# One transformer layer: prompt and paged decode attention, gated branches, convolutional feed-forward

A Trainium2 kernel in Tile, and a series of changes to it. Each change is traced through the code, then its result is given.

`run` walks `self.slots`; each slot loads one block of weight columns, splits it into high and low F32R parts, multiplies it into a PSUM tile from `G`, and has an evac function consume the sums. Side work such as attention, paged decode, pooling and norms lives in generators in `self.chains`, which `advance` steps while the slots go by. Tiles come from tagged pools: `kp` has 4 slots of tag K, `tp` 11 of tag T, `bp` 11 of tag B, and `pt` 4 PSUM banks. Decode loads cache pages through `kp`, multiplies keys on GpSimd, and reduces them on the Vector engine. Tile derives semaphores from the traced reads and writes, but how far a chain has come at a given slot is set by the count of turns.

## The inputs

The reference program's inputs, by name, type and shape:

~~~text
x_prompt: float32 [1, 512, 1024]
x_sample: float32 [8, 1, 1024]
cache_k: float32 [1, 80, 128, 4, 128]
cache_v: float32 [1, 80, 128, 4, 128]
page_table: int32 [8, 8]
state_pool: float32 [1, 8, 15, 512]
state_conv: float32 [1, 8, 2, 5632]
norm1_g: float32 [1, 1024]
w_in: float32 [1, 1024, 6144]
a_vnorm_g: float32 [1, 512]
a_ws: float32 [1, 4, 128, 128]
a_bs: float32 [1, 4, 128]
b_qnorm_g: float32 [1, 64]
b_knorm_g: float32 [1, 64]
b_lq1: float32 [1, 64]
b_lk1: float32 [1, 64]
b_lq2: float32 [1, 64]
b_lk2: float32 [1, 64]
b_subln_g: float32 [1, 128]
c_w: float32 [1, 4, 128, 128]
c_scale: float32 [1, 512]
p_a: float32 [1, 512, 1024]
p_b: float32 [1, 512, 1024]
p_c: float32 [1, 512, 1024]
w_o: float32 [1, 1024, 1024]
norm2_g: float32 [1, 1024]
f_up: float32 [1, 1024, 5632]
f_conv_w: float32 [1, 3, 5632]
f_conv_b: float32 [1, 5632]
f_down: float32 [1, 2816, 1024]
~~~

## The kernel

This version passes the check below. Parts that the changes do not touch are left out, as marked.

~~~python
from contextlib import ExitStack
import concourse.bass as bass
import concourse.tile as tile
from concourse import mybir
from concourse.masks import make_identity
F32 = mybir.dt.float32
F32R = mybir.dt.float32r
BF16 = mybir.dt.bfloat16
I32 = mybir.dt.int32
AF = mybir.ActivationFunctionType
ALU = mybir.AluOpType
AX = mybir.AxisListType
PSUM = bass.MemoryType.PSUM
DRAM = bass.MemoryType.DRAM
P = 128
D = 1024
KD = D // P
SEQ = 512
NB = 8
NTOK = SEQ + NB
HALF = NTOK // 2
NT = SEQ // P
NH = 4
NPG = 8
N_POOL = 80
D_FF = 2816
NF = D_FF // P
WINS = (2, 4, 8, 16)
EPS = 1e-6
LAM_INIT = 0.2
QSCALE = 0.125
NEG = -1e30
C_U, C_VA, C_Q, C_K, C_V, C_Z = 0, 512, 1024, 1536, 2048, 2560
C_GA, C_GB, C_GC = 3072, 4096, 5120
F_GROUPS = (tuple(range(0, 8)), tuple(range(8, 16)), tuple(range(16, NF)))
def split2(ap):
    return ap.rearrange("p (a b) -> p a b", a=2)
class Layer:
    def __init__(self, ctx, tc, i, o):
        self.tc, self.nc, self.i, self.o = tc, tc.nc, i, o
        ep = ctx.enter_context
        self.cp = ep(tc.tile_pool(name="cp", bufs=1))
        self.hp = ep(tc.tile_pool(name="hp", bufs=1))
        self.bp = ep(tc.tile_pool(name="bp", bufs=11))
        self.kp = ep(tc.tile_pool(name="kp", bufs=4))
        self.tp = ep(tc.tile_pool(name="tp", bufs=11))
        self.sp = ep(tc.tile_pool(name="sp", bufs=24))
        self.wr = ep(tc.tile_pool(name="wr", bufs=3))
        self.ws = ep(tc.tile_pool(name="ws", bufs=2))
        self.pg = ep(tc.tile_pool(name="pg", bufs=2, space=PSUM))
        self.pt = ep(tc.tile_pool(name="pt", bufs=4, space=PSUM))
        self.dp = ep(tc.tile_pool(name="dp", bufs=1, space=DRAM))
        self.chains = []
        self.later = []
        self.raw = {}
        self.wsp = {}
    def B(self, name, dt=F32):
        return self.bp.tile([P, 4, NTOK], dt, tag="B", name=name)
    def T(self, name, dt=F32, n=528):
        return self.tp.tile([P, 528], dt, tag="T", name=name)[:, :n]
    def K(self, name, dt=F32):
        return self.kp.tile([P, 2, NTOK], dt, tag="K", name=name)
    def S(self, name, n=2, dt=F32):
        return self.sp.tile([P, 16], dt, tag="S", name=name)[:, :n]
    def G(self, name="g"):
        return self.pg.tile([P, 2, 512], F32, tag="g", name=name)
    def TP(self, name="t"):
        return self.pt.tile([P, 512], F32, tag="t", name=name)
    def C(self, name, shape, dt=F32):
        return self.cp.tile(shape, dt, tag=name, name=name)
    def stt(self, out, in0, s, in1, op0, op1):
        self.nc.vector.scalar_tensor_tensor(out=out, in0=in0, scalar=s, in1=in1, op0=op0, op1=op1)
    def split(self, hi, lo, src, pool=False):
        self.nc.scalar.copy(hi, src)
        (self.nc.gpsimd if pool else self.nc.vector).tensor_tensor(out=lo, in0=src, in1=hi, op=ALU.subtract)
    def rsqrt(self, ss, scale, nm):
        nc = self.nc
        n, f = ss.shape
        x = self.S(f"rx_{nm}", f)[0:n]
        y = self.S(f"ry_{nm}", f)[0:n]
        t = self.S(f"rt_{nm}", f)[0:n]
        nc.vector.tensor_scalar(out=x, in0=ss, scalar1=scale, scalar2=EPS, op0=ALU.mult, op1=ALU.add)
        yi = y.bitcast(I32)
        nc.vector.tensor_scalar(out=yi, in0=x.bitcast(I32), scalar1=1, scalar2=None, op0=ALU.arith_shift_right)
        nc.vector.tensor_scalar(out=yi, in0=yi, scalar1=-1.0, scalar2=1597463007.0, op0=ALU.mult, op1=ALU.add)
        for _ in range(3):
            self.stt(t, y, -0.5, y, ALU.mult, ALU.mult)
            nc.vector.tensor_tensor(out=t, in0=t, in1=x, op=ALU.mult)
            self.stt(y, t, 1.5, y, ALU.add, ALU.mult)
        return y
    def diag(self, r, n, nm):
        dg = self.T(f"dg{nm}", n=P)
        self.nc.vector.tensor_scalar(
            out=dg[0:n, 0:n], in0=self.ident[0:n, 0:n], scalar1=r, scalar2=None, op0=ALU.mult
        )
        return dg[0:n, 0:n]
    def row(self, dst, dg, n):
        self.nc.tensor.matmul(dst, self.ones[0:n, :], dg, start=True, stop=True)
    def w_load(self, n):
        if n >= len(self.slots):
            return
        nm, src, nk = self.slots[n][:3]
        raw = self.wr.tile([P, KD, P], F32, tag="wr", name=f"wr_{nm}")[:, :nk]
        self.nc.sync.dma_start(raw, src.rearrange("(k p) c -> p k c", p=P))
        self.raw[n] = raw
    def w_split(self, n):
        if n >= len(self.slots):
            return
        nm, _, nk = self.slots[n][:3]
        raw = self.raw.pop(n)
        hi = self.ws.tile([P, KD, P], F32R, tag="wh", name=f"wh_{nm}")[:, :nk]
        lo = self.ws.tile([P, KD, P], F32R, tag="wl", name=f"wl_{nm}")[:, :nk]
        self.split(hi, lo, raw)
        self.wsp[n] = (hi, lo)
    def advance(self, n=None):
        todo = self.turn if n is None else self.turn[:n]
        self.turn = self.turn[len(todo):]
        for g in todo:
            if next(g, self) is self:
                self.chains.remove(g)
    def start(self, *gens):
        self.chains += gens
        self.turn += gens
    def run_slot(self, n):
        nm, _, nk, xs, evac, before = self.slots[n]
        nc = self.nc
        self.turn = list(self.chains)
        later, self.later = self.later, []
        for fn in later:
            fn()
        self.long = nk > 4
        self.w_split(n + 1)
        self.w_load(n + 3)
        if before:
            before()
        xs = xs()
        ps = self.G(f"g_{nm}")
        wh, wl = self.wsp.pop(n)
        per = -(-len(self.turn) // max(1, nk - 1))
        for k, (xh, xl) in enumerate(xs):
            h, l = wh[:, k], wl[:, k]
# ... lines 142 to 151 left out
    def consts(self):
        nc, c = self.nc, self.C
        self.ident = c("ident", [P, P])
        make_identity(nc, self.ident)
        self.ones = c("ones", [P, P])
        nc.gpsimd.memset(self.ones, 1.0)
    def consts2(self):
        nc, c, i = self.nc, self.C, self.i
        self.identb = c("identb", [P, P], BF16)
        nc.gpsimd.tensor_copy(self.identb, self.ident)
        self.maskb = c("maskb", [P, P], BF16)
        nc.gpsimd.memset(self.maskb, 0.0)
        nc.gpsimd.affine_select(
            out=self.maskb, in_=self.maskb, compare_op=ALU.is_ge, fill=NEG, base=0,
            pattern=[[-1, P]], channel_multiplier=1,
        )
        self.pair = c("pair", [64, 32])
        nc.gpsimd.memset(self.pair, 1.0)
        for base, cm, st in ((0, 1, -2), (1, -1, 2)):
            nc.gpsimd.affine_select(
                out=self.pair, in_=self.pair, compare_op=ALU.is_ge, fill=0.0, base=base,
                pattern=[[st, 32]], channel_multiplier=cm,
            )
        self.sel = c("sel", [120, 4, NB])
# ... lines 176 to 301 left out
    def state_copies(self):
        nc, i, o = self.nc, self.i, self.o
        nc.scalar.dma_start(o["new_pool_sample"][0, :, 0:14, :], i["state_pool"][0, :, 1:15, :])
        nc.scalar.dma_start(o["new_conv_sample"][0, :, 0, :], i["state_conv"][0, :, 1, :])
    def begin(self):
# ... lines 307 to 350 left out
        H = self.hp.tile([P, KD, NTOK], F32R, tag="Hh", name="Hh"), self.hp.tile([P, KD, NTOK], F32R, tag="Hl", name="Hl")
# ... lines 352 to 355 left out
        self.xscr = self.dp.tile([P, KD, NTOK], F32, name="xscr")
        def save():
            for a in range(2):
                nc.sync.dma_start(self.xscr[:, 4 * a:4 * a + 4, :], xT[a])
        self.later.append(save)
        self.hx = [(H[0][:, k], H[1][:, k]) for k in range(KD)]
    def evac_raw(self, nm, j):
        def fn(pv):
            if j == 0:
                setattr(self, nm, self.B(nm))
            self.nc.scalar.copy(split2(getattr(self, nm)[:, j]), pv)
        return fn
    def to_tok(self, z, t, nm):
        n = P if t < NT else NB
        tp = self.TP(f"t_{nm}{t}")
        for h in range(NH):
            self.nc.tensor.transpose(tp[0:n, h * P:(h + 1) * P], z[:, h, t * P:t * P + n], self.ident)
        return tp[0:n], n
    def qk_norm(self, nm, t):
        nc, o = self.nc, self.o
        isq = nm == "q"
        gB = self.qkg[:, 0 if isq else 1]
        tp, n = self.to_tok(self.zq if isq else self.zk, t, nm)
        h3 = lambda a: a.rearrange("p (c d) -> p c d", d=64)
        zn = self.T(f"{nm}n{t}", n=512)[0:n]
        nc.scalar.activation(zn, tp, AF.Square)
        ss = self.S(f"ss{nm}{t}", 8)[0:n]
        nc.vector.tensor_reduce(out=ss, in_=h3(zn), op=ALU.add, axis=AX.X)
        r = self.rsqrt(ss, 1.0 / 64, f"{nm}{t}")
        nc.vector.tensor_tensor(out=h3(zn), in0=h3(tp), in1=r.unsqueeze(2).to_broadcast([n, 8, 64]), op=ALU.mult)
        if t == NT or not isq:
            nc.vector.tensor_tensor(
                out=h3(zn), in0=h3(zn), in1=gB[0:n].unsqueeze(1).to_broadcast([n, 8, 64]), op=ALU.mult
            )
        yield
        if t == NT:
            scr = self.dp.tile([NB, 512], F32, name=f"{nm}scr")
            setattr(self, f"{nm}scr", scr)
            nc.sync.dma_start(scr, zn)
            if not isq:
                nc.sync.dma_start(o["new_k_sample"][0].rearrange("b o h e -> (b o) (h e)"), zn)
            return
        if not isq:
            nc.sync.dma_start(o["new_k_prompt"][0, 0].rearrange("t h e -> t (h e)")[t * P:(t + 1) * P], zn)
        bp = self.TP(f"b_{nm}{t}")
        for h in range(NH):
            nc.tensor.transpose(bp[:, h * P:(h + 1) * P], zn[:, h * P:(h + 1) * P], self.ident)
        if t == 0:
            setattr(self, f"{nm}T", self.B(f"{nm}T"))
        nc.scalar.activation(
            getattr(self, f"{nm}T")[:, :, t * P:(t + 1) * P], bp.rearrange("p (h t) -> p h t", h=NH), AF.Copy,
            scale=self.qg if isq else 1.0,
        )
    def v_tok(self, t):
        nc, o = self.nc, self.o
        if t == 0:
            self.vtok = self.B("vtok")
        tp, n = self.to_tok(self.zv, t, "v")
        if t < NT:
            dst = self.vtok[:, t, 0:512]
            nc.scalar.copy(dst, tp)
            yield
            nc.sync.dma_start(o["new_v_prompt"][0, 0].rearrange("t h e -> t (h e)")[t * P:(t + 1) * P], dst)
        else:
            dst = self.T("v_s", n=512)[0:NB]
            nc.scalar.copy(dst, tp)
            yield
            self.vscr = self.dp.tile([NB, 512], F32, name="vscr")
            nc.sync.dma_start(self.vscr, dst)
            nc.sync.dma_start(o["new_v_sample"][0].rearrange("b o h e -> (b o) (h e)"), dst)
    def attn(self, h, qis):
        nc = self.nc
        blocks = []
        st = [self.TP(f"s_a{h}{qis[0]}{c}") for c in range(2)]
        pt = [self.T(f"p{h}{qis[0]}{c}", n=512) for c in range(2)]
        o = 0
        for qi in qis:
            n, q0 = (qi + 1) * P, qi * P
            s = [t[:, o:o + n] for t in st]
            p = [t[:, o:o + n] for t in pt]
            o += n
            for c in range(2):
                c0 = 64 * c
                nc.tensor.matmul(
                    s[c], self.qT[c0:c0 + 64, h, q0:q0 + P], self.kT[c0:c0 + 64, h, 0:n], start=True, stop=False
                )
                nc.tensor.matmul(s[c][:, q0:n], self.identb, self.maskb, start=False, stop=True)
            mx = self.S(f"mx{h}{qi}")
            sm = self.S(f"sm{h}{qi}")
            for c in range(2):
                nc.vector.tensor_reduce(out=mx[:, c:c + 1], in_=s[c], op=ALU.max, axis=AX.X)
            nc.vector.tensor_scalar(out=mx, in0=mx, scalar1=-QSCALE, scalar2=None, op0=ALU.mult)
            for c in range(2):
                nc.scalar.activation(
                    p[c], s[c], AF.Exp, bias=mx[:, c:c + 1], scale=QSCALE, accum_out=sm[:, c:c + 1]
                )
            blocks.append((qi, n, p, sm))
        for qi, n, p, sm in blocks:
            nc.vector.reciprocal(sm, sm)
            nc.vector.tensor_scalar(out=sm[:, 1:2], in0=sm[:, 1:2], scalar1=self.nlam, scalar2=None, op0=ALU.mult)
            nc.vector.tensor_scalar(out=p[1], in0=p[1], scalar1=sm[:, 1:2], scalar2=None, op0=ALU.mult)
            self.stt(p[0], p[0], sm[:, 0:1], p[1], ALU.mult, ALU.add)
        yield
        tp = self.TP(f"t_a{h}{qis[0]}")
        wT = self.T(f"wT{h}{qis[0]}")
        c = 0
        for qi, n, p, sm in blocks:
            for b in range(qi + 1):
                nc.tensor.transpose(tp[:, c:c + P], p[0][:, b * P:(b + 1) * P], self.ident)
                c += P
        nc.scalar.copy(wT[:, 0:c], tp[:, 0:c])
        yield
        if qis[0] == 0:
            self.oT[h] = self.T(f"oT{h}", n=SEQ), self.S(f"oss{h}", NT)
        oT, oss = self.oT[h]
        op = self.TP(f"o_a{h}{qis[0]}")
        c = 0
        for m, (qi, n, p, sm) in enumerate(blocks):
            ov = op[:, m * P:(m + 1) * P]
            for b in range(qi + 1):
                nc.tensor.matmul(
                    ov, wT[:, c:c + P], self.vtok[:, b, h * P:(h + 1) * P], start=(b == 0), stop=(b == qi)
                )
                c += P
            ot = oT[:, qi * P:(qi + 1) * P]
            nc.scalar.activation(ot, ov, AF.Square, accum_out=oss[:, qi:qi + 1])
            nc.vector.tensor_copy(ot, ov)
        if qis[-1] < NT - 1:
            return
        r = self.rsqrt(oss, 1.0 / P, f"sub{h}")
        o4 = oT.rearrange("p (t e) -> p t e", t=NT)
        nc.vector.tensor_tensor(out=o4, in0=o4, in1=r.unsqueeze(2).to_broadcast([P, NT, P]), op=ALU.mult)
        yield
        tp = self.TP(f"t_o{h}")
        for t in range(NT):
            nc.tensor.transpose(tp[:, t * P:(t + 1) * P], o4[:, t], self.ident)
        if h == 0:
            self.ob = self.B("ob")
        nc.scalar.activation(self.ob[:, h, 0:SEQ], tp, AF.Copy, scale=self.sg)
    def kv_load(self, cache, b, u, nm):
        nc = self.nc
        t = self.K(f"{nm}{b}{u}").rearrange("p a b -> p (a b)")[:, 0:1024]
        for j in range(2):
            e = b * NPG + 2 * u + j
            r = nc.sync.value_load(self.ptab[0:1, e:e + 1], min_val=0, max_val=N_POOL - 1)
            nc.sync.dma_start(
                t[:, j * 512:(j + 1) * 512], cache[0, bass.ds(r, 1)].rearrange("a p h e -> p (a h e)")
            )
        return t
    def decode(self):
        nc, i = self.nc, self.i
        self.S_all = self.C("S_all", [P, NPG, NB, 8])
        units = [(b, u) for b in range(NB) for u in range(4)]
        vunits = [(2 * g + a, u) for g in range(NB // 2) for u in range(4) for a in range(2)]
        loads = [lambda x=x: self.kv_load(i["cache_k"], *x, "kc") for x in reversed(units)]
        ready = []
        qB = {}
        def load(n):
            for _ in range(n):
                if loads:
                    ready.append(loads.pop()())
        def load_q(b):
            if b < NB:
                qB[b] = self.T(f"qB{b}", n=512)
                nc.sync.dma_start(qB[b], self.qscr[b].partition_broadcast(P))
        load_q(0)
        load(4)
        yield
        done = []
        while units or done:
            for (b, u), kt in done:
                nc.vector.tensor_reduce(
                    out=self.S_all[:, 2 * u:2 * u + 2, b, :], in_=kt.rearrange("p (g c d) -> p g c d", g=2, d=64),
                    op=ALU.add, axis=AX.X,
                )
            load(len(done))
            done = []
            for _ in range(self.krate()):
                if units:
                    b, u = units.pop(0)
                    kt = ready.pop(0)
                    if u == 0:
                        load_q(b + 1)
                    k3 = kt.rearrange("p (g f) -> p g f", g=2)
                    nc.gpsimd.tensor_tensor(
                        out=k3, in0=k3, in1=qB[b].unsqueeze(1).to_broadcast([P, 2, 512]), op=ALU.mult
                    )
                    done.append(((b, u), kt))
            yield
        pt = self.K("dp").rearrange("p a b -> p (a b)")[0:64]
        loads += [lambda x=x: self.kv_load(i["cache_v"], *x, "vc") for x in reversed(vunits)]
        load(3)
        yield from self.dec_softmax(pt)
        load(1)
        acc = {}
        done = []
        while vunits or done:
            for b, a in done:
                op = self.TP(f"t_ov{b}")
                for h in range(NH):
                    nc.tensor.matmul(op[:, h:h + 1], a[:, h * P:(h + 1) * P], self.ones[:, 0:1], start=True, stop=True)
                nc.vector.tensor_copy(self.oS[:, :, b], op[:, 0:NH])
            done = []
            for _ in range(self.vrate()):
                if not vunits:
                    break
                b, u = vunits.pop(0)
                vt = ready.pop(0)
                if u == 0:
                    acc[b] = self.T(f"acc{b}", n=512)
                for j in range(2):
                    first = u == 0 and j == 0
                    if b % 2:
                        dst = acc[b] if first else self.T(f"vs{b}{u}{j}", n=512)
                        for h in range(NH):
                            nc.scalar.activation(
                                dst[:, h * P:(h + 1) * P], vt[:, j * 512 + h * P:j * 512 + (h + 1) * P], AF.Copy,
                                scale=self.wd[:, 2 * u + j, b * NH + h:b * NH + h + 1],
                            )
                        if not first:
                            nc.gpsimd.tensor_tensor(out=acc[b], in0=acc[b], in1=dst, op=ALU.add)
                        continue
                    for h in range(NH):
# ... lines 579 to 581 left out
                        if first:
                            nc.vector.tensor_scalar(out=a, in0=v, scalar1=w, scalar2=None, op0=ALU.mult)
                        else:
                            self.stt(a, v, w, a, ALU.mult, ALU.add)
                load(1)
                if u == 3:
                    done.append((b, acc[b]))
            yield
        yield from self.dec_out()
    def dec_softmax(self, pt):
        nc = self.nc
        qs, ks = self.T("q_s", n=512)[0:NB], self.T("k_s", n=512)[0:NB]
        nc.sync.dma_start(qs, self.qscr)
        nc.sync.dma_start(ks, self.kscr)
        sp = [self.TP(f"s_dec{a}") for a in range(2)]
        for g in range(NPG):
            nc.tensor.transpose(
                sp[g // 4][0:64, (g % 4) * P:(g % 4 + 1) * P], self.S_all[:, g].rearrange("p b c -> p (b c)"), self.ident
            )
        for a in range(2):
            nc.vector.tensor_copy(pt[:, a * 512:(a + 1) * 512], sp[a][0:64])
        yield
        nc.vector.tensor_tensor(out=qs, in0=qs, in1=ks, op=ALU.mult)
        sn = self.S("sn", 8)[0:NB]
        nc.vector.tensor_reduce(out=sn, in_=qs.rearrange("p (c d) -> p c d", d=64), op=ALU.add, axis=AX.X)
        nk = self.T("nk", n=64)[0:NB]
        nk3 = nk.rearrange("p (b c) -> p b c", b=NB)
        nc.vector.tensor_copy(nk3, sn.unsqueeze(1).to_broadcast([NB, NB, 8]))
        nc.gpsimd.affine_select(
            out=nk3, in_=nk3, compare_op=ALU.is_equal, fill=NEG, base=0, pattern=[[1, NB], [0, 8]], channel_multiplier=-1
        )
        yield
        tn = self.TP("t_nk")
        nc.tensor.transpose(tn[0:64, 0:NB], nk, self.ident[0:NB, 0:NB])
        nc.vector.tensor_copy(pt[:, 1024:1032], tn[0:64, 0:NB])
        mx = self.S("dmx", 1)[0:64]
        nc.vector.tensor_reduce(out=mx, in_=pt[:, 0:1032], op=ALU.max, axis=AX.X)
        nc.vector.tensor_scalar(out=mx, in0=mx, scalar1=-QSCALE, scalar2=None, op0=ALU.mult)
        sm = self.S("dsm", 1)[0:64]
        nc.scalar.activation(pt[:, 0:1032], pt[:, 0:1032], AF.Exp, bias=mx, scale=QSCALE, accum_out=sm)
        nc.vector.reciprocal(sm, sm)
        nc.vector.tensor_tensor(out=sm, in0=sm, in1=self.fsel, op=ALU.mult)
        nc.vector.tensor_scalar(out=pt[:, 0:1032], in0=pt[:, 0:1032], scalar1=sm, scalar2=None, op0=ALU.mult)
        yield
        yield
        wp = self.TP("t_w")
        for g in range(NPG):
            nc.tensor.matmul(wp[:, g * 32:(g + 1) * 32], pt[:, g * P:(g + 1) * P], self.pair, start=True, stop=True)
        nc.tensor.matmul(wp[0:NB, 256:288], pt[:, 1024:1032], self.pair, start=True, stop=True)
        self.wd = self.C("wd", [P, NPG, 32])
        nc.vector.tensor_copy(self.wd, wp[:, 0:256].rearrange("p (g j) -> p g j", g=NPG))
# ... lines 633 to 636 left out
    def dec_out(self):
# ... lines 638 to 640 left out
        yield
        op = self.TP("t_on")
        for h in range(NH):
            nc.tensor.matmul(
                op[:, h * NB:(h + 1) * NB], vs[:, h * P:(h + 1) * P], self.wn[:, :, h], start=True, stop=True
            )
        o = self.oS.rearrange("p h b -> p (h b)")
        nc.vector.tensor_tensor(out=o, in0=o, in1=op[:, 0:32], op=ALU.add)
        yield
        tp = self.TP("t_os")
        nc.tensor.transpose(tp[0:32, 0:P], o, self.ident)
        ot = self.T("ot_s", n=P)[0:32]
        ss = self.S("ss_os", 1)[0:32]
        nc.scalar.activation(ot, tp[0:32, 0:P], AF.Square, accum_out=ss)
        r = self.rsqrt(ss, 1.0 / P, "subs")
# ... lines 656 to 662 left out
    def evac_z(self, j):
        def fn(pv):
            nc = self.nc
            zp = self.T(f"zp{j}")
            zs = self.S(f"zs{j}", NB)
            nc.gpsimd.memset(zp[:, 0:16], 0.0)
            nc.scalar.copy(zp[:, 16:16 + HALF], pv[:, 0])
            nc.scalar.copy(zp[:, 16 + HALF:528], pv[:, 1, 0:SEQ - HALF])
            nc.vector.tensor_copy(zs, pv[:, 1, SEQ - HALF:HALF])
            self.chains.append(self.pool(j, WINS[j], zp, zs))
        return fn
    def pool_state(self):
        nc = self.nc
        st = self.T("stp", n=512)
        nc.scalar.dma_start(st[0:120], self.i["state_pool"][0].rearrange("b r c -> (b r) c"))
        self.och, self.ocl = self.B("och", F32R), self.B("ocl", F32R)
        self.ztail = self.C("ztail", [P, 4, 23])
        self.psum = self.C("psum", [P, 4, NB])
        yield
        tp = self.TP("t_ps")
        for j in range(4):
            nc.tensor.matmul(tp[:, j * NB:(j + 1) * NB], st[0:120, j * P:(j + 1) * P], self.sel[:, j], start=True, stop=True)
        nc.vector.tensor_copy(self.psum, tp[:, 0:32].rearrange("p (j b) -> p j b", j=4))
# ... lines 686 to 711 left out
    def pool_tail(self):
        nc, o = self.nc, self.o
        tp = self.TP("t_zt")
        for j in range(4):
            nc.tensor.transpose(tp[0:23, j * P:(j + 1) * P], self.ztail[:, j], self.ident)
        zt = self.T("zt", n=512)
        nc.vector.tensor_copy(zt[0:23], tp[0:23])
        yield
        nc.sync.dma_start(o["new_pool_prompt"][0, 0], zt[0:15])
        nc.sync.dma_start(o["new_pool_sample"][0, :, 14, :], zt[15:23])
    def gelu(self, t):
        f = t.rearrange("p a b -> p (a b)")
        self.nc.scalar.activation(f, f, AF.Gelu_apprx_tanh)
# ... lines 725 to 755 left out
    def pair_of(self, nm, src):
        hi, lo = self.B(f"{nm}h", F32R), self.B(f"{nm}l", F32R)
        f = lambda t: t.rearrange("p a b -> p (a b)")
        self.split(f(hi), f(lo), f(src))
        setattr(self, f"{nm}h", hi)
        setattr(self, f"{nm}l", lo)
    def evac_gate(self, br, j):
        def fn(pv):
            self.sgt = self.T(f"sg{br}{j}", n=NTOK)
            self.nc.scalar.activation(split2(self.sgt), pv, AF.Sigmoid)
        return fn
    def evac_merge(self, br, j):
        def fn(pv):
            nc = self.nc
            sg = self.sgt
            if br == "c" and j % 4 == 0:
                self.mg.append(self.B(f"mg{j}"))
            m = self.mg[j // 4][:, j % 4]
            if br == "c":
                nc.vector.tensor_tensor(out=split2(m), in0=pv, in1=split2(sg), op=ALU.mult)
                return
            nc.vector.tensor_tensor(out=split2(sg), in0=pv, in1=split2(sg), op=ALU.mult)
            if br == "a":
                nc.gpsimd.tensor_tensor(out=m, in0=m, in1=sg, op=ALU.add)
                return
            if j % 4 == 0:
                self.mh.append(self.B(f"mh{j}", F32R))
                self.ml.append(self.B(f"ml{j}", F32R))
            if j < KD - 1:
                nc.gpsimd.tensor_tensor(out=m, in0=m, in1=sg, op=ALU.add)
                self.later.append(lambda: self.split(self.mh[j // 4][:, j % 4], self.ml[j // 4][:, j % 4], m))
            else:
                nc.vector.tensor_tensor(out=m, in0=m, in1=sg, op=ALU.add)
                self.split(self.mh[1][:, 3], self.ml[1][:, 3], m)
        return fn
    def load_xT(self):
        self.xT = [self.B("yT0"), self.B("yT1")]
        for a in range(2):
            self.nc.sync.dma_start(self.xT[a], self.xscr[:, 4 * a:4 * a + 4, :])
        self.H2 = (
            self.hp.tile([P, KD, NTOK], F32R, tag="Hh", name="H2h"),
            self.hp.tile([P, KD, NTOK], F32R, tag="Hl", name="H2l"),
        )
        self.acc = self.T("ssacc", n=NTOK)
    def evac_o(self, j):
        def fn(pv):
            nc = self.nc
            H = self.H2
            xj = self.xT[j // 4][:, j % 4]
            nc.vector.tensor_tensor(out=split2(xj), in0=pv, in1=split2(xj), op=ALU.add)
            nc.scalar.activation(H[0][:, j], xj, AF.Copy, scale=self.n2(j))
            self.stt(H[1][:, j], xj, self.n2(j), H[0][:, j], ALU.mult, ALU.subtract)
            if j == 0:
                nc.scalar.activation(self.acc, xj, AF.Square)
                return
            sq = self.T(f"sq2_{j}", n=NTOK)
            nc.scalar.activation(sq, xj, AF.Square)
            (nc.vector if j == KD - 1 else nc.gpsimd).tensor_tensor(out=self.acc, in0=self.acc, in1=sq, op=ALU.add)
            if j == KD - 1:
                self.hx = [(H[0][:, k], H[1][:, k]) for k in range(KD)]
        return fn
    def norm2(self):
        nc = self.nc
        tp = self.TP("t_n2")
        for t in range(NT + 1):
            n = P if t < NT else NB
            nc.tensor.matmul(tp[0:n, t:t + 1], self.acc[:, t * P:t * P + n], self.ones[:, 0:1], start=True, stop=True)
        ss = self.S("ss_n2", NT + 1)
        nc.vector.memset(ss, 1.0)
        nc.vector.tensor_copy(ss[:, 0:NT], tp[:, 0:NT])
        nc.vector.tensor_copy(ss[0:NB, NT:NT + 1], tp[0:NB, NT:NT + 1])
        r = self.rsqrt(ss, 1.0 / D, "n2")
        dg = [self.diag(r[0:P if t < NT else NB, t:t + 1], P if t < NT else NB, f"b{t}") for t in range(NT + 1)]
        yield
        rp, rq = self.TP("r2_p"), self.TP("r2_s")
        for t in range(NT + 1):
            self.row(rp[:, t * P:(t + 1) * P] if t < NT else rq[:, 0:NB], dg[t], P if t < NT else NB)
        self.rB2 = self.C("rB2", [P, NTOK])
        nc.scalar.copy(self.rB2[:, 0:SEQ], rp)
        nc.scalar.copy(self.rB2[:, SEQ:NTOK], rq[:, 0:NB])
        self.held()
    def evac_up(self, p, s):
        m = p + s * NF
        def conv(pv):
            nc = self.nc
            if s == 0:
                self.upt, self.cvt = self.K(f"up{p}"), self.K(f"cv{p}")
            u, c = self.upt[:, s], self.cvt[:, s]
            nc.vector.tensor_tensor(out=split2(u), in0=pv, in1=split2(self.rB2), op=ALU.mult)
            nc.gpsimd.tensor_copy(self.utail[:, :, m], u[:, NTOK - 10:NTOK])
            nc.scalar.activation(
                c[:, 0:SEQ], u[:, 0:SEQ], AF.Identity, bias=self.cb[:, m:m + 1], scale=self.cw2[:, m:m + 1]
            )
            self.stt(c[:, SEQ:NTOK], u[:, SEQ:NTOK], self.cw2[:, m:m + 1], self.sconv[:, :, m], ALU.mult, ALU.add)
            self.stt(c[:, 1:SEQ], u[:, 0:SEQ - 1], self.cw1[:, m:m + 1], c[:, 1:SEQ], ALU.mult, ALU.add)
            self.stt(c[:, 2:SEQ], u[:, 0:SEQ - 2], self.cw0[:, m:m + 1], c[:, 2:SEQ], ALU.mult, ALU.add)
            if s == 0:
                nc.scalar.activation(c, c, AF.Silu)
                return
            g = p // 8
            q = p - 8 * g
            if q % 4 == 0:
                self.act[g].append((self.B(f"ah{p}", F32R), self.B(f"al{p}", F32R)))
            ah, al = (t[:, q % 4] for t in self.act[g][q // 4])
            a = self.cvt[:, 0]
            nc.vector.tensor_tensor(out=a, in0=a, in1=c, op=ALU.mult)
            self.split(ah, al, a)
        def fn(pv):
            if m == 0:
                self.held = lambda: conv(pv)
            else:
                conv(pv)
        return fn
    def act_xs(self, g):
        n = len(F_GROUPS[g])
        return [tuple(t[:, q % 4] for t in self.act[g][q // 4]) for q in range(n)]
    def evac_down(self, g, j):
        def fn(pv):
            nc = self.nc
            xj = self.xT[j // 4][:, j % 4]
            nc.vector.tensor_tensor(out=split2(xj), in0=pv, in1=split2(xj), op=ALU.add)
            if g == len(F_GROUPS) - 1:
                y = self.y_out(j, xj)
                self.chains.append(y)
        return fn
    def y_out(self, j, xj):
        nc = self.nc
        tp = self.TP(f"t_y{j}")
        for t in range(NT):
            nc.tensor.transpose(tp[:, t * P:(t + 1) * P], xj[:, t * P:(t + 1) * P], self.ident)
# ... lines 886 to 891 left out
        if j % 4 == 0:
            self.ysp = self.TP(f"s_ys{j}")
        nc.tensor.transpose(self.ysp[0:NB, (j % 4) * P:(j % 4 + 1) * P], xj[:, SEQ:NTOK], self.ident)
        if j % 4 == 3:
            ys = self.T(f"ys{j}", n=512)[0:NB]
# ... lines 897 to 901 left out
    def conv_tail(self):
        nc, o = self.nc, self.o
        M2 = 2 * NF
        for q in range(5):
            tp = self.TP(f"t_ct{q}")
            nc.tensor.transpose(
                tp[0:88, 0:P], self.utail[:, 2 * q:2 * q + 2, :].rearrange("p t m -> p (t m)"), self.ident
            )
            ct = self.T(f"ct{q}", n=P)
            nc.scalar.copy(ct[0:88], tp[0:88, 0:P])
            yield
            if q == 0:
                nc.sync.dma_start(o["new_conv_prompt"][0, 0].rearrange("t (m f) -> (t m) f", f=P), ct[0:88])
            else:
                for a in range(2):
                    nc.sync.dma_start(
# ... lines 918 to 920 left out
    def plan(self):
        i = self.i
        S = []
        hx = lambda: self.hx
        at = {}
        def on(slot, fn):
            at.setdefault(slot, []).append(fn)
        def win(nm, col, evac):
            S.append([nm, i["w_in"][0, :, col:col + P], KD, hx, evac, None])
# ... lines 930 to 937 left out
        def branch(x):
            return lambda: [(getattr(self, f"{x}h")[:, k], getattr(self, f"{x}l")[:, k]) for k in range(4)]
# ... lines 940 to 947 left out
        def ups(ps):
            for p in ps:
                for s in range(2):
                    m = p + s * NF
                    S.append([f"f{m}", i["f_up"][0, :, m * P:(m + 1) * P], KD, hx, self.evac_up(p, s), None])
        def downs(g):
            ch = F_GROUPS[g]
            r0 = ch[0] * P
            for j in range(KD):
                S.append([f"d{g}{j}", i["f_down"][0, r0:r0 + len(ch) * P, j * P:(j + 1) * P], len(ch),
                          lambda g=g: self.act_xs(g), self.evac_down(g, j), None])
        ups(range(0, 9))
        downs(0)
# ... lines 961 to 964 left out
        self.mg, self.mh, self.ml = [], [], []
        self.act = [[], [], []]
        self.oT = {}
        go = lambda *g: (lambda: self.start(*(x() for x in g)))
        on("zq0", self.consts2)
        on("zq0", go(self.chan_rows))
        on("zq1", go(self.lam_rows))
        on("zq2", go(self.mix_rows))
        q = lambda t: (lambda: self.qk_norm("q", t))
        k = lambda t: (lambda: self.qk_norm("k", t))
        v = lambda t: (lambda: self.v_tok(t))
        on("zk0", go(q(4), q(0)))
        on("zk1", go(q(1)))
# ... lines 978 to 988 left out
        for h in range(NH):
            for n, qis in enumerate(((0, 1), (2,), (3,))):
                on(names[a0 + 3 * h + n], go(lambda h=h, qis=qis: self.attn(h, qis)))
        on("u0", go(self.pool_tail))
        on("u0", lambda: self.gelu(self.va))
        on("cg0", lambda: self.gelu(self.u))
        for t in range(NT + 1):
            on(f"cg{2 + t}", go(lambda t=t: self.gmlp(t)))
        on("ag0", lambda: self.pair_of("oa", self.u))
        on("bg0", lambda: self.pair_of("ob", self.ob))
        on("bg1", go(self.conv_rows))
        on("bg2", self.state_copies)
        on("bg4", self.load_xT)
        on("f0", go(self.norm2))
        on("d10", go(self.conv_tail))
        ki = {"zk": 2, "zv": 2, "z": 2, "va": 2, "u": 2, "cg": 2, "cp": 1, "ag": 2, "ap": 1, "bg": 2, "bp": 1}
        pre = lambda: self.cur.rstrip("0123456789")
        self.krate = lambda: ki[pre()]
        self.vrate = lambda: ki[pre()]
        for s in S:
            s[5] = (lambda fs: lambda: [f() for f in fs])(at.pop(s[0], []))
        assert not at, at
    def run(self):
        self.plan()
        with self.tc.manual_schedule():
            self.begin()
            for n in range(len(self.slots)):
                self.cur = self.slots[n][0]
                self.run_slot(n)
            while self.chains:
                self.turn = list(self.chains)
                self.advance()
_INS = [
    "x_prompt", "x_sample", "cache_k", "cache_v", "page_table", "state_pool", "state_conv", "norm1_g", "w_in",
    "a_vnorm_g", "a_ws", "a_bs", "b_qnorm_g", "b_knorm_g", "b_lq1", "b_lk1", "b_lq2", "b_lk2", "b_subln_g",
    "c_w", "c_scale", "p_a", "p_b", "p_c", "w_o", "norm2_g", "f_up", "f_conv_w", "f_conv_b", "f_down",
]
_OUTS = [
# ... lines 1027 to 1033 left out
def kernel(**inputs):
    import numpy as _np
    import concourse.bacc as _bacc
    from concourse.bass_utils import run_bass_kernel_spmd as _run
    nc = _bacc.Bacc("TRN2", target_bir_lowering=False, num_devices=1)
    arrays, ins, outs = {}, {}, {}
    for name in _INS:
        a = _np.ascontiguousarray(inputs[name])
        arrays[f"in_{name}"] = a
        ins[name] = nc.dram_tensor(f"in_{name}", a.shape, mybir.dt.from_np(a.dtype), kind="ExternalInput").ap()
    for name, shape in _OUTS:
        outs[name] = nc.dram_tensor(f"out_{name}", shape, F32, kind="ExternalOutput").ap()
    with tile.TileContext(nc) as tc, ExitStack() as ctx:
        Layer(ctx, tc, ins, outs).run()
    r = _run(nc, [arrays], core_ids=[0])
    return tuple(r.results[0][f"out_{name}"] for name, _ in _OUTS)
~~~

## The check

Each version is built for the chip and then run in the instruction-level simulator with its race detector on. The run must end, and the outputs must be finite and agree with the reference within bounds. A version can fail by a data race (a PSUM bank conflict among them), a semaphore race, a deadlock, NaN or inf, wrong values, a read of memory that it has not written, or a refusal by the build. The simulator fills memory that was never written with NaN and refuses most reads of bytes that still belong to an earlier tile. Tile gives a tile its slot at its first write; tiles of one tag take their slots in the order in which the code first writes them, while other ready work may be reordered; a deadlock over slots is found when the kernel is built.

## Change 1, to the kernel above

~~~diff
--- before.py
+++ after.py
@@ -426,14 +426,16 @@
     def attn(self, h, qis):
         nc = self.nc
         blocks = []
-        st = [self.TP(f"s_a{h}{qis[0]}{c}") for c in range(2)]
-        pt = [self.T(f"p{h}{qis[0]}{c}", n=512) for c in range(2)]
-        o = 0
         for qi in qis:
             n, q0 = (qi + 1) * P, qi * P
-            s = [t[:, o:o + n] for t in st]
-            p = [t[:, o:o + n] for t in pt]
-            o += n
+            if n <= 256:
+                t = self.TP(f"s_a{h}{qi}")
+                s = [t[:, c * n:(c + 1) * n] for c in range(2)]
+                pt = self.T(f"p{h}{qi}", n=2 * n)
+                p = [pt[:, c * n:(c + 1) * n] for c in range(2)]
+            else:
+                s = [self.TP(f"s_a{h}{qi}{c}")[:, 0:n] for c in range(2)]
+                p = [self.T(f"p{h}{qi}{c}", n=n) for c in range(2)]
             for c in range(2):
                 c0 = 64 * c
                 nc.tensor.matmul(
@@ -442,8 +444,13 @@
                 nc.tensor.matmul(s[c][:, q0:n], self.identb, self.maskb, start=False, stop=True)
             mx = self.S(f"mx{h}{qi}")
             sm = self.S(f"sm{h}{qi}")
-            for c in range(2):
-                nc.vector.tensor_reduce(out=mx[:, c:c + 1], in_=s[c], op=ALU.max, axis=AX.X)
+            if n <= 256:
+                nc.vector.tensor_reduce(
+                    out=mx, in_=t[:, 0:2 * n].rearrange("p (c n) -> p c n", c=2), op=ALU.max, axis=AX.X
+                )
+            else:
+                for c in range(2):
+                    nc.vector.tensor_reduce(out=mx[:, c:c + 1], in_=s[c], op=ALU.max, axis=AX.X)
             nc.vector.tensor_scalar(out=mx, in0=mx, scalar1=-QSCALE, scalar2=None, op0=ALU.mult)
             for c in range(2):
                 nc.scalar.activation(
@@ -1001,7 +1008,7 @@
         on("bg4", self.load_xT)
         on("f0", go(self.norm2))
         on("d10", go(self.conv_tail))
-        ki = {"zk": 2, "zv": 2, "z": 2, "va": 2, "u": 2, "cg": 2, "cp": 1, "ag": 2, "ap": 1, "bg": 2, "bp": 1}
+        ki = {"zk": 2, "zv": 2, "z": 1, "va": 1, "u": 2, "cg": 2, "cp": 1, "ag": 2, "ap": 1, "bg": 2, "bp": 1}
         pre = lambda: self.cur.rstrip("0123456789")
         self.krate = lambda: ki[pre()]
         self.vrate = lambda: ki[pre()]
~~~

In attn each query block gets its own score and probability tiles, with both halves in one tile and one max reduction up to 256 columns, and the z and va entries of ki drop to 1. Two things are to be checked: whether decode still fills the sample columns of self.ob before pair_of reads them, and whether the second start=True matmul in t leaves the first half's scores intact.

z and va are 512 columns each, four slots apiece. With `krate` at 1 these eight slots take at most eight units where they could take sixteen, and decode carries the rest into later slots. `pair_of` at `bg0` reads all of `f(src)`, while attn writes only `self.ob[:, h, 0:SEQ]`; no printed line holds `bg0` back until decode has ended. Whether the lag reaches that far rests on lines left out, but a fault there would be met later: `self.ob` is first requested in the last step of attn for h = 0, after that head's score matmuls.

For h = 0, qi = 0, n is 128 and t is one bank. The c = 0 group closes with its mask matmul, and the c = 1 `start=True` clears written-bits, not data. But c = 0 contracts partitions 0 to 63 and c = 1 contracts 64 to 127: two row tiles, both writing all 128 partitions of that bank. The mask matmul between them is no semaphore wait. The Trainium skill (PSUM) leaves ordering row tiles on one bank to software, and no line orders these, so the score writes in t race.

Verdict: it fails with a data race.

Result: the version failed with a data race.

~~~text
PsumBankConflict: PSUM bank conflict (core 0): PE WRITE(s_a00_1693) and the earlier PE WRITE(s_a00_1693) both use PSUM bank 6, partitions 0-31, and nothing orders them: the earlier instruction is PE instruction #758 and engine PE is only synchronized with PE instructions through #731. PSUM collision: two Tensor Engine matmuls from different row tiles (stationary operands at SBUF partitions 0 and 64, tiling mode 64x128) write the same PSUM bank quadrant (partitions 0-127 and 0-127) without ordering. The PE array runs different row tiles of one tiling mode concurrently; on trn2 this is NRT error 1004 (PSUM_COLLISION) at 4 or more fp32 columns per matmul and silently wrong sums at 1-2 columns. Order the two with a semaphore wait, or put them on different banks. (neuron-cc's scheduler fences such pairs, in a pass concourse does not run; Tile serializes the accesses to each PSUM bank.)
[cut]
~~~

## Change 2, to the kernel above

~~~diff
--- before.py
+++ after.py
@@ -507,7 +507,9 @@
         self.S_all = self.C("S_all", [P, NPG, NB, 8])
         units = [(b, u) for b in range(NB) for u in range(4)]
         vunits = [(2 * g + a, u) for g in range(NB // 2) for u in range(4) for a in range(2)]
-        loads = [lambda x=x: self.kv_load(i["cache_k"], *x, "kc") for x in reversed(units)]
+        loads = [lambda x=x: self.kv_load(i["cache_k"], *x, "kc") for x in units]
+        loads += [lambda x=x: self.kv_load(i["cache_v"], *x, "vc") for x in vunits]
+        loads.reverse()
         ready = []
         qB = {}
         def load(n):
~~~

The loads list in decode now starts with all the cache_k loads followed by all the cache_v loads, and the later loads += line for cache_v stays as it is. Two things are to be checked: whether each tile popped from ready belongs to the unit popped from vunits, and whether kp has a slot for pt at its first write before any "vc" tile is consumed.

The list now pops 32 key loads and then 32 value loads. The key phase requests `load(4)` once and `load(len(done))` for 32 finished units, 36 in all, so four value tiles are loaded there: (0,0), (1,0), (0,1), (1,1). The kept `loads +=` then puts a second full value list on the end that `pop()` takes from, so `load(3)` begins with (0,0) again. In `ready` the fifth value tile is that repeat, while the fifth of `vunits` is (0,2): a mismatch, but one in a loop that is not reached.

By then the 32 key tiles are released, and the four value tiles hold all 4 slots of `kp`. The second vc00 needs a fifth. The held tiles are read only in the value loop, whose weights, as in `scale=self.wd[...]`, come from `self.wd`. `dec_softmax` writes `self.wd` from `pt`. The first write of `pt` stands behind the repeated loads in tag K's order and needs a slot too. So vc00 waits for a release that waits for `pt`, and `pt` waits behind vc00: the circle is closed.

Verdict: it deadlocks.

Result: the version deadlocked.

~~~text
DeadlockException: Deadlock detected!
Tile vc00_3607 (needed by I-3617, InstDMACopy from kernel.py::501) is waiting for a slot of tag 'K' of pool 'kp' (bufs=4); all of that tag's slots are held by vc00_3350, vc01_3494, vc10_3371, vc11_3515.
If the tiles on a line above must be live at the same time, raise bufs= for their tag or give some of them another tag.
  line 1048, in kernel: with tile.TileContext(nc) as tc, ExitStack() as ctx:
~~~

## Change 3, to the kernel above

~~~diff
--- before.py
+++ after.py
@@ -426,14 +426,16 @@
     def attn(self, h, qis):
         nc = self.nc
         blocks = []
-        st = [self.TP(f"s_a{h}{qis[0]}{c}") for c in range(2)]
-        pt = [self.T(f"p{h}{qis[0]}{c}", n=512) for c in range(2)]
-        o = 0
         for qi in qis:
             n, q0 = (qi + 1) * P, qi * P
-            s = [t[:, o:o + n] for t in st]
-            p = [t[:, o:o + n] for t in pt]
-            o += n
+            if n <= 256:
+                t = self.TP(f"s_a{h}{qi}")
+                s = [t[:, c * n:(c + 1) * n] for c in range(2)]
+                pt = self.T(f"p{h}{qi}", n=2 * n)
+                p = [pt[:, c * n:(c + 1) * n] for c in range(2)]
+            else:
+                s = [self.TP(f"s_a{h}{qi}{c}")[:, 0:n] for c in range(2)]
+                p = [self.T(f"p{h}{qi}{c}", n=n) for c in range(2)]
             for c in range(2):
                 c0 = 64 * c
                 nc.tensor.matmul(
~~~

In attn each query block now requests its own score and probability tiles, and blocks of up to 256 columns keep both halves side by side in one tile of each kind. Two things are to be checked: whether the first half's accumulation in t is complete before the second half's start=True matmul, and whether each block's p stays in its own live tile until the transposes read it.

For each c, attn issues a score matmul with `start=True, stop=False` and then the identb, maskb matmul with `stop=True`. In program order the first half's group is closed before c = 1 starts, and that start clears written-bits over the bank, not data. As accumulation, the first half stands.

The blocks of (0, 1) request one T tile each, and (2,) and (3,) request two. `tp` has 11 slots, `blocks` carries each p to the transposes of `p[0]`, and no tile is released before its last reader. That place holds too.

The bank decides. `TP` gives [P, 512] of F32, one 2 KiB bank. At h = 0, qi = 0, `s[0]` is columns 0:128 and `s[1]` is 128:256 of it. With `c0 = 64 * c` the operands start at partition 0 and then at 64: two different 64-row tiles of the array. The Trainium skill (PSUM) lists two such writes to one bank and quadrant as a collision that software must prevent. Both cover partitions 0 to 127 with no wait between them, so the two score matmuls race.

Verdict: it fails with a data race.

Result: the version failed with a data race.

~~~text
PsumBankConflict: PSUM bank conflict (core 0): PE WRITE(s_a00_1694) and the earlier PE WRITE(s_a00_1694) both use PSUM bank 6, partitions 0-31, and nothing orders them: the earlier instruction is PE instruction #758 and engine PE is only synchronized with PE instructions through #731. PSUM collision: two Tensor Engine matmuls from different row tiles (stationary operands at SBUF partitions 0 and 64, tiling mode 64x128) write the same PSUM bank quadrant (partitions 0-127 and 0-127) without ordering. The PE array runs different row tiles of one tiling mode concurrently; on trn2 this is NRT error 1004 (PSUM_COLLISION) at 4 or more fp32 columns per matmul and silently wrong sums at 1-2 columns. Order the two with a semaphore wait, or put them on different banks. (neuron-cc's scheduler fences such pairs, in a pass concourse does not run; Tile serializes the accesses to each PSUM bank.)
[cut]
~~~

## Change 4, to the kernel above

~~~diff
--- before.py
+++ after.py
@@ -842,30 +842,35 @@
                 self.upt, self.cvt = self.K(f"up{p}"), self.K(f"cv{p}")
             u, c = self.upt[:, s], self.cvt[:, s]
             nc.vector.tensor_tensor(out=split2(u), in0=pv, in1=split2(self.rB2), op=ALU.mult)
-            nc.gpsimd.tensor_copy(self.utail[:, :, m], u[:, NTOK - 10:NTOK])
-            nc.scalar.activation(
-                c[:, 0:SEQ], u[:, 0:SEQ], AF.Identity, bias=self.cb[:, m:m + 1], scale=self.cw2[:, m:m + 1]
-            )
-            self.stt(c[:, SEQ:NTOK], u[:, SEQ:NTOK], self.cw2[:, m:m + 1], self.sconv[:, :, m], ALU.mult, ALU.add)
-            self.stt(c[:, 1:SEQ], u[:, 0:SEQ - 1], self.cw1[:, m:m + 1], c[:, 1:SEQ], ALU.mult, ALU.add)
-            self.stt(c[:, 2:SEQ], u[:, 0:SEQ - 2], self.cw0[:, m:m + 1], c[:, 2:SEQ], ALU.mult, ALU.add)
-            if s == 0:
-                nc.scalar.activation(c, c, AF.Silu)
-                return
-            g = p // 8
-            q = p - 8 * g
-            if q % 4 == 0:
-                self.act[g].append((self.B(f"ah{p}", F32R), self.B(f"al{p}", F32R)))
-            ah, al = (t[:, q % 4] for t in self.act[g][q // 4])
-            a = self.cvt[:, 0]
-            nc.vector.tensor_tensor(out=a, in0=a, in1=c, op=ALU.mult)
-            self.split(ah, al, a)
+            self.chains.append(self.conv_rest(p, s, m, u, c))
         def fn(pv):
             if m == 0:
                 self.held = lambda: conv(pv)
             else:
                 conv(pv)
         return fn
+    def conv_rest(self, p, s, m, u, c):
+        nc = self.nc
+        cv0 = self.cvt[:, 0]
+        nc.gpsimd.tensor_copy(self.utail[:, :, m], u[:, NTOK - 10:NTOK])
+        nc.scalar.activation(
+            c[:, 0:SEQ], u[:, 0:SEQ], AF.Identity, bias=self.cb[:, m:m + 1], scale=self.cw2[:, m:m + 1]
+        )
+        self.stt(c[:, SEQ:NTOK], u[:, SEQ:NTOK], self.cw2[:, m:m + 1], self.sconv[:, :, m], ALU.mult, ALU.add)
+        self.stt(c[:, 1:SEQ], u[:, 0:SEQ - 1], self.cw1[:, m:m + 1], c[:, 1:SEQ], ALU.mult, ALU.add)
+        self.stt(c[:, 2:SEQ], u[:, 0:SEQ - 2], self.cw0[:, m:m + 1], c[:, 2:SEQ], ALU.mult, ALU.add)
+        if s == 0:
+            nc.scalar.activation(c, c, AF.Silu)
+            return
+        g = p // 8
+        q = p - 8 * g
+        if q % 4 == 0:
+            self.act[g].append((self.B(f"ah{p}", F32R), self.B(f"al{p}", F32R)))
+        ah, al = (t[:, q % 4] for t in self.act[g][q // 4])
+        a = cv0
+        nc.vector.tensor_tensor(out=a, in0=a, in1=c, op=ALU.mult)
+        self.split(ah, al, a)
+        yield
     def act_xs(self, g):
         n = len(F_GROUPS[g])
         return [tuple(t[:, q % 4] for t in self.act[g][q // 4]) for q in range(n)]
~~~

The part of conv after the multiplication by rB2 moves into a generator conv_rest, which conv appends to self.chains to run in a later turn. Two things are to be checked: whether self.cvt is still the tile of the same p when conv_rest first runs and takes cv0, and whether act and utail are written before the down matmuls and conv_tail read them.

In the printed lines `self.cvt` is assigned only in `conv` with s == 0, called from an evac, or for m = 0 from `norm2` through `self.held()`. The slot of p = 0, s = 1 needs `self.upt` from that held call in its own evac, so a slot's turn runs before its evac; `per` is sized to empty the turn in nk - 1 steps. A `conv_rest` appended by an evac enters the next slot's `list(self.chains)`. For s = 1 that is the slot of p + 1, whose evac has not yet replaced `self.cvt`; after p = 8 it is `d00`, which replaces nothing. For p = 0 both generators run in order in slot `f1`. So `cv0` belongs to the same p.

Group 0 ends at p = 7, whose rest runs in slot `f8`, before `d00`. `conv_tail` at `d10` reads all 44 columns of `utail`, so every up slot precedes it. There the turn already holds the last `conv_rest`, and `before()` appends `conv_tail` behind it. That same turn completes `act[2]`, ahead of the last group's down slots. Every write is traced before its reader.

Verdict: it passes the check.

Result: the version passed the check.
